# A change to a kernel

A Trainium2 kernel in raw Bass. Each change is traced through the code before it is run; then its result is given, and at the end why.

## The inputs

From the reference program:

~~~python
D_MODEL = 1024
BATCH = 1
SEQ = 1024
DEPTH = 2
DEC_BATCH = 1
DEC_SEQ = 32
PAST_LEN = 2048
CHUNK = 64
HEAD_DIM = 64
A_HEADS = 6
A_KV_HEADS = 2
A_GROUP = A_HEADS // A_KV_HEADS
WINDOW = 128
A_PAST_CHUNKS = WINDOW // CHUNK
B_HEADS = 5
B_PAST_CHUNKS = 8
B_REACH = B_PAST_CHUNKS * CHUNK
B_MAX_REL = 256
B_REL_SIZE = B_MAX_REL + CHUNK
C_HEADS = 5
C_QBLOCK = 128
FORGET_BIAS = 3.0
T5_BUCKETS = 32
T5_MAX_DIST = 128
D_FF = 4 * D_MODEL
ALPHA = (2 * DEPTH) ** 0.25
BETA = (8 * DEPTH) ** -0.25
LN_EPS = 1e-5
RMS_EPS = 1e-6
A_Q_W = A_HEADS * HEAD_DIM
A_KV_W = A_KV_HEADS * HEAD_DIM
B_W = B_HEADS * HEAD_DIM
C_W = C_HEADS * HEAD_DIM
IN_SIZES = (A_Q_W, A_KV_W, A_KV_W, B_W, B_W, B_W, C_W, C_W, C_W, C_HEADS)
IN_W = sum(IN_SIZES)
IN_SPLITS = tuple(sum(IN_SIZES[: i + 1]) for i in range(len(IN_SIZES) - 1))
kernel_name = "hybrid_streaming_encoder_step"
_drawn_inputs = setup_inputs
def setup_inputs(seed: int = 0) -> dict:
    key = jax.random.key(seed)
    ks = jax.random.split(key, 32)
    f32 = jnp.float32
    def nrm(k, shape, s=1.0):
        return s * jax.random.normal(k, shape, f32)
    la = min(WINDOW, PAST_LEN)
    lb = min(B_REACH, PAST_LEN)
    return {
        "x_prompt": nrm(ks[0], (BATCH, SEQ, D_MODEL)),
        "x_sample": nrm(ks[1], (DEC_BATCH, DEC_SEQ, D_MODEL)),
        "cache_a_k": nrm(ks[2], (DEPTH, DEC_BATCH, la, A_KV_HEADS, HEAD_DIM)),
        "cache_a_v": nrm(ks[3], (DEPTH, DEC_BATCH, la, A_KV_HEADS, HEAD_DIM)),
        "cache_b_k": nrm(ks[4], (DEPTH, DEC_BATCH, lb, B_HEADS, HEAD_DIM)),
        "cache_b_v": nrm(ks[5], (DEPTH, DEC_BATCH, lb, B_HEADS, HEAD_DIM)),
        "cache_c_k": nrm(ks[6], (DEPTH, DEC_BATCH, PAST_LEN, C_HEADS, HEAD_DIM)),
        "cache_c_v": nrm(ks[7], (DEPTH, DEC_BATCH, PAST_LEN, C_HEADS, HEAD_DIM)),
        "cache_c_lf": jax.nn.log_sigmoid(nrm(ks[8], (DEPTH, DEC_BATCH, PAST_LEN, C_HEADS)) + FORGET_BIAS),
        "c_prompt": nrm(ks[9], (BATCH, D_MODEL)),
        "c_sample": nrm(ks[10], (DEC_BATCH, D_MODEL)),
        "w_ada": nrm(ks[11], (DEPTH, D_MODEL, 6 * D_MODEL), D_MODEL ** -0.5),
        "b_ada": nrm(ks[12], (DEPTH, 6 * D_MODEL), 0.02),
        "w_in": nrm(ks[13], (DEPTH, D_MODEL, IN_W), D_MODEL ** -0.5),
        "a_sink": nrm(ks[14], (DEPTH, A_HEADS), 0.5),
        "t5_table": nrm(ks[15], (T5_BUCKETS, A_HEADS), 0.5),
        "b_rel": nrm(ks[16], (DEPTH, B_HEADS, B_REL_SIZE), 0.5),
        "b_f": FORGET_BIAS + nrm(ks[17], (DEPTH, C_HEADS), 0.5),
        "g_out": 1.0 + nrm(ks[18], (DEPTH, D_MODEL), 0.05),
        "w_out": nrm(ks[19], (DEPTH, D_MODEL, D_MODEL), BETA * D_MODEL ** -0.5),
        "ln1_g": 1.0 + nrm(ks[20], (DEPTH, D_MODEL), 0.05),
        "ln1_b": nrm(ks[21], (DEPTH, D_MODEL), 0.02),
        "w1": nrm(ks[22], (DEPTH, D_MODEL, D_FF), D_MODEL ** -0.5),
        "w2": nrm(ks[23], (DEPTH, D_FF, D_MODEL), BETA * D_FF ** -0.5),
        "ln2_g": 1.0 + nrm(ks[24], (DEPTH, D_MODEL), 0.05),
        "ln2_b": nrm(ks[25], (DEPTH, D_MODEL), 0.02),
    }
def setup_inputs(seed=0):
    import zlib
    import numpy as np
    out = dict(_drawn_inputs(seed))
    spreads = {}
    factors = {'cache_c_lf': 4.447, 'a_sink': 8.0, 'g_out': 3.925}
    for name, (base, spread) in spreads.items():
        noise = np.random.default_rng([zlib.crc32(name.encode()), seed]).standard_normal(out[name].shape)
        drawn = base * np.exp(spread * noise) if base else spread * noise
        out[name] = jnp.asarray(drawn.astype(out[name].dtype))
    for name, factor in factors.items():
        out[name] = (out[name] * factor).astype(out[name].dtype)
    return out
~~~

## The kernel

This version passes the check below. Parts that the changes do not touch are left out, as marked.

~~~python
import math
from contextlib import ExitStack
import numpy as np
import concourse.bass as bass
from concourse import mybir
F32 = mybir.dt.float32
F32R = mybir.dt.float32r
ALU = mybir.AluOpType
ACT = mybir.ActivationFunctionType
AX_X = mybir.AxisListType.X
P = 128
D = 1024
KT = D // P
DEPTH = 2
SEQ, DEC = 1024, 32
PAST = 2048
T = SEQ + DEC
NPT = SEQ // P
NTT = NPT + 1
NB = 352
HD = 64
AH, AKV, BH, CH = 6, 2, 5, 5
# ... lines 23 to 29 left out
FF = 4096
MLP_BLK = FF // 256
# ... lines 32 to 34 left out
ADA_B = 24
# ... lines 36 to 40 left out
VC = VF // V_CH
# ... lines 42 to 44 left out
def rows_of(t):
    return P if t < NPT else DEC
def build(nc, io):
# ... lines 48 to 53 left out
    scr_c = nc.dram_tensor("scr_condition", [2, D], F32, kind="Internal").ap()
# ... lines 55 to 65 left out
    def at(name, off, shape, dt=F32):
        assert sbase + off + size(shape) <= limit, (name, sbase + off + size(shape), limit)
        return nc.alloc_sbuf_tensor_at(name, shape, dt, offset=sbase + off)
    with ExitStack() as ctx:
# ... lines 70 to 76 left out
        ident = keep("ident", [P, P])
# ... lines 78 to 83 left out
        mods = keep("mods", [P, 48, 2])
# ... lines 85 to 92 left out
        rsb = keep("tile_rsqrt", [P, 5, 3 * NTT])
        mx = keep("row_max", [P, 4, 6])
        fig = at("row_figures", pos[0], [P, 7, NTT])
        nmx = keep("neg_max", [P, 2 * NPT])
        den = keep("denominator", [P, 2 * NPT])
        esk = keep("exp_sink", [P, 2 * NPT])
        rden = keep("inv_denominator", [P, 2 * NPT])
        W0 = pos[0]
        WB = 4 * VW
# ... lines 102 to 104 left out
        U0 = W0 + 6 * WB
        Q0 = U0 + 67584
        ada_w = [at(f"w_ada{s}", U0 + s * 8192, [P, CW]) for s in range(max(ADA_PE))]
        ada_a = [at(f"w_ada_a{s}", U0 + ADA_PE[0] * 8192 + s * 4096, [P, D]) for s in range(ADA_SLOTS)]
        c_rows = at("c_rows", Q0 + 8448, [P, 2, D])
# ... lines 110 to 117 stand in the diff
        wo_hi = w_hi + [at(f"w_out_hi{s}", Q0 + 8192 + 16384 * s, [P, CW], F32R) for s in range(2)]
        wo_lo = w_lo + [at(f"w_out_lo{s}", Q0 + 16384 + 16384 * s, [P, CW], F32R) for s in range(2)]
        x_all = at("row_tiles", Q0 + 40960, [P, NTT, D])
# ... lines 121 to 132 left out
        g_x, g_u, g_e, g_l = (at(f"gate_{n}", Z0 + 192 * i, [P, NTT, CH]) for i, n in enumerate("xuel"))
        turned = [at(f"turned_tile{s}", Q0 + 4096 * s, [P, SEQ]) for s in range(2)]
# ... lines 135 to 140 stand in the diff
        h_r = [at(f"h_relu{m}", H0 + 33792 + 4224 * m, [P, T]) for m in range(2)]
        v_hl = [at(f"v_parts{s}", U0 + 4096 * s, [P, NPT, 2, HD], F32R) for s in range(2)]
        A0 = U0 + 55296
# ... lines 144 to 174 left out
        sink_two = at("sink_of_two", Q0 + 75264, [2 * DEC, 3])
        psum = ctx.enter_context(nc.psum_tensor("psum", [P, 8, 512], F32))
        lin = [psum[:, 0:3, 0:NB], psum[:, 3:6, 0:NB]]
        wide = [psum[:, 2 * i:2 * i + 2, :].rearrange("p a b -> p (a b)") for i in range(4)]
        tr2 = [w.rearrange("p (b c) -> p b c", c=P) for w in wide]
        all_sems = []
        def S(name):
            s = sem(name)
            all_sems.append(s)
            return s
# ... lines 185 to 187 left out
        class Own:
            def __init__(self, eng, own):
                self.eng, self.own, self.count, self.last = eng, own, counts, None
            def did(self, ins, s=None):
                s = self.own if s is None else s
                ins.then_inc(s, 1)
                self.count[id(s)] = self.count.get(id(s), 0) + 1
                self.last = (s, self.count[id(s)])
            def settle(self):
                self.eng.wait_ge(*self.last)
# ... lines 198 to 204 left out
        ada_in = [sem(f"ada_loaded{s}") for s in range(ADA_SLOTS)]
# ... lines 206 to 213 stand in the diff
                ada_loads[s] += 1
                free = ada_begun + i - len(bufs) + 1 if i >= len(bufs) else 0
                plan.append((lw, m, bufs[s], ada_in[s], 16 * ada_loads[s], free))
# ... lines 217 to 219 left out
        def sp_conditions(sp, stage, l, first=0, last=None):
            for lw, m, buf, loaded, count, free in ada_tiles[stage, l][first:last]:
                if free:
                    sp.wait_ge(ada_used, free)
                sp.dma_start(buf[:], io["w_ada_t"][lw, m]).then_inc(loaded, 16)
        def conditions(own, plan, rows, products):
            for lw, m, buf, loaded, count, free in plan:
                own.eng.wait_ge(loaded, count)
                for c in range(2):
                    if own.last:
                        own.settle()
                    own.did(own.eng.tensor_tensor_reduce(products, buf[:], rows[:, c, :], 1.0, 0.0, ALU.mult, ALU.add,
                                                         mods[:, m, c:c + 1]))
                own.settle()
                own.eng.sem_inc(ada_used, 1)
        def add_bias(own, l, first, last, src, scales):
            for c in range(2):
                own.did(own.eng.tensor_tensor(mods[:, first:last, c], src[:, first:last, c], b_ada[:, l, first:last],
                                              ALU.add))
            if scales is not None:
                own.settle()
                own.did(own.eng.tensor_scalar(mods[:, scales:scales + 8, :], mods[:, scales:scales + 8, :], 1.0, None,
                                              ALU.add))
        raw_in = [S("weights_loaded0"), S("weights_loaded1")]
        raw_free, w_ready, w_used, pool_step = S("raw_free"), S("weights_split"), S("split_free"), S("pool_steps")
# ... lines 245 to 261 left out
        def sp_weights(sp, l, first, count):
            def load(n, s):
                sp.wait_ge(raw_free, n + 1)
                if width(n) == VW:
                    src = io["w_v"][l * V_CH + (n - K_CH)]
                elif isinstance(n, int) and n < K_CH:
                    src = io["w_all"][l * CHUNKS + n]
                else:
                    src = io["w_all"][l * CHUNKS + (n - V_CH)]
                sp.dma_start(raw[s][:, 0:width(n)], src).then_inc(raw_in[s], 16)
            if first < IN_CH:
                for n in range(first, first + count):
                    load(n, n % 2)
            else:
                pairs(sp, first, count, load)
# ... lines 277 to 304 left out
        def tile_stats(own, x, t, done=None):
# ... lines 306 to 313 left out
        def tile_roots(act, w, count, var_ready, log_done, root_ready):
# ... lines 315 to 317 left out
            act.activation(rsb[:, 2, 0:w], rsb[:, 1, 0:w], ACT.Exp, scale=-0.5).then_inc(root_ready, 1)
# ... lines 319 to 328 left out
        def tile_figures(own, eps, count, var_ready, root_ready, done):
            own.settle()
            own.did(own.eng.tensor_scalar(rsb[:, 0, 0:NTT], mvb[:, :, 1], eps, None, ALU.add), var_ready)
            refine_tiles(own, NTT, count, root_ready, None)
# ... lines 333 to 339 stand in the diff
            mm.then_inc(t_turned, 1)
# ... lines 341 to 348 stand in the diff
                    depth(k - 1)
        def turned_project(pe, use, n, s, done):
            def depth(k):
                if k == 0:
                    pe.wait_ge(w_ready, n + 1)
                for m in range(2):
                    c = 256 * k + P * m
                    for b in range(3):
                        for w, a in ((w_hi, u_hi), (w_lo, u_hi), (w_hi, u_lo)):
                            mm = pe.matmul(lin[m][:, b, :], w[s][:, c:c + P], a[:, k, b * NB:(b + 1) * NB],
                                           start=(k == 0 and w is w_hi and a is u_hi), stop=(k == KT - 1 and a is u_lo))
                    if k == KT - 1:
                        mm.then_inc(done, 1)
            turned_feed(pe, use, depth)
        def read_turned_rows(act, use, scale, shift, between=None):
# ... lines 364 to 375 left out
        def split_turned_rows(own, use, scale, shift):
# ... lines 377 to 394 left out
            for k in range(KT):
# ... lines 396 to 399 left out
                dve.tensor_tensor(lo, turned[k % 2][:], hi.bitcast(F32), ALU.subtract).then_inc(t_lo, 1)
        def turn(pe, dst, src, r, done):
            for k in range(KT):
                mm = pe.transpose(dst[:, k, 0:r], src[0:r, k * P:(k + 1) * P], ident[0:r, 0:r])
            mm.then_inc(done, 1)
        t_turned, t_read, t_lo = S("rows_turned"), S("turned_rows_read"), S("turned_rows_low")
        r_var, r_log, r_root, dve_step = S("rows_var"), S("rows_log"), S("rows_root"), S("dve_steps")
# ... lines 407 to 410 left out
                                              S("b_cache_rows_stored"))
# ... lines 412 to 418 stand in the diff
        d_kb, d_qb, d_pool, d_mask, d_sc, d_lg, d_nm, d_ex, d_es = (
# ... lines 420 to 426 left out
        e_kev = [S("e_cache_read_even"), S("e_cache_read_odd")]
        e_ldc, e_ldv = S("e_long_cache_loaded"), S("e_long_values_loaded")
        e_two = S("e_queries_of_two")
        e_bias = [S("e_bias0"), S("e_bias1")]
        e_sc, e_lg, e_nm, e_ex, e_es = S("e_scores"), S("e_logits"), S("e_negmax"), S("e_probs"), S("e_sink")
# ... lines 432 to 435 left out
        f_rms_act = S("f_normed_act")
        f_figures, f_rms_bc, f_sq = S("f_figures"), S("f_normed_bc"), S("f_squares")
        f_rms = S("f_normed")
        f_ln, f_gp, f_gate = S("f_ln_loaded"), S("f_gate_rows"), S("f_gate_read")
        f_var, f_root, f_fig, f_yn, f_x1, f_sum, f_xn = (S("f_variances"), S("f_roots"), S("f_row_figures"), S("f_sum_normed"),
                                                         S("f_x1"), S("f_second_sums"), S("f_x1_normed"))
# ... lines 442 to 448 stand in the diff
        i_read = S("i_turned_read")
        heads = []
        for h in range(AH):
            heads.append(("a", h, h % 3, h // 3, 0, HD * (h // 3), HD * h))
        for h in range(BH):
            heads.append(("b", h, 3 + h // 2, h % 2, 1 + h // 2, 128 + HD * h, 384 + HD * h))
# ... lines 455 to 461 stand in the diff
                r = rows_of(t)
                x = x_all[0:r, t, :]
                eng.tensor_scalar(x, x, rsb[0:r, 4, t:t + 1], rsb[0:r, 3, t:t + 1], ALU.mult, ALU.add).then_inc(done, 1)
        def norm_rows_act(act, tiles, done):
            for t in tiles:
                r = rows_of(t)
                x = x_all[0:r, t, :]
                act.activation(x, x, ACT.Identity, bias=rsb[0:r, 3, t:t + 1], scale=rsb[0:r, 4, t:t + 1]).then_inc(done, 1)
        def sp_chunks(sp, l):
            for s in range(ADA_PE[l]):
                sp.dma_start(ada_w[s][:], io["w_ada_k"][l, s]).then_inc(ada_ch[min(s, ADA_PE[0])], 16)
# ... lines 473 to 596 left out
        for l in range(DEPTH):
# ... lines 598 to 627 left out
            with nc.Block() as block:
                @block.sync
                def _(sp):
                    sp.dma_start(r_x[:], io["cache_lf_rows"][l]).then_inc(b_rld, 16)
                    for name, keep_rows in (("a", WIN - DEC), ("b", REACH - DEC)):
                        for kv in "kv":
                            sp.dma_start(io[f"s_{name}_{kv}"][l, 0, 0:keep_rows].rearrange("t h d -> t (h d)"),
# ... lines 635 to 640 stand in the diff
                        r = rows_of(t)
                        for g, c0, w, row in cache_parts(t):
                            dst = io[("p_" if t < NPT else "s_") + f"{g}_{kv}"][l, 0, row:row + r]
                            sp.dma_start(dst.rearrange("t h d -> t (h d)"), src[0:r, c0:c0 + w]).then_inc(done, 16)
# ... lines 645 to 648 left out
                    if l == 0:
                        for h in range(AH):
                            sp.dma_start(scr_a[h:h + 1].rearrange("a (q n) -> a q n", n=EXT_A),
                                         row_a[h:h + 1, :].rearrange("a (q n) -> a q n", q=1).broadcast_to([1, P, EXT_A]))\
                                .then_inc(b_bias, 16)
                    for h in range(l * BH, (l + 1) * BH):
# ... lines 655 to 666 stand in the diff
# ... lines 667 to 674 left out
                    sp.dma_start(io["lf_rows"][l], f_lf[:]).then_inc(b_fout, 16)
# ... lines 676 to 747 left out
                def _(act):
# ... lines 749 to 775 left out
                    for j in range(NTT * V_CH):
# ... lines 777 to 780 left out
                        act.activation(v_tok[0:rows_of(t), t, n * VC:(n + 1) * VC], psum[0:rows_of(t), j % 6, 0:VC],
                                       ACT.Copy).then_inc(b_ev, 1)
                        if t >= 1:
                            sums(8 * n + 18 + t - 1, 8 * n + 18 + t)
                    for q in range(Q_TILES):
# ... lines 786 to 788 left out
                        if q == 0:
                            act.wait_ge(b_gdve, 5)
                            act.activation(g_e[:], g_u[:], ACT.Exp, scale=-1.0).then_inc(b_gact, 1)
# ... lines 792 to 794 left out
                            act.activation(g_u[:], g_l[:], ACT.Exp, scale=-1.0).then_inc(b_gact, 1)
                @block.vector
# ... lines 797 to 802 stand in the diff
                                                   ALU.mult, ALU.add))
                    dve.wait_ge(b_small, 1)
# ... lines 805 to 810 stand in the diff
                        if t >= 1:
                            dve.wait_ge(b_kout, stores_to(t))
                        for half in range(2):
# ... lines 814 to 819 stand in the diff
                    own.settle()
                    dve.wait_ge(b_ev, V_EV)
                    bias = b_f[:].rearrange("p (t h) -> p t h", t=1)
# ... lines 823 to 866 left out
            with nc.Block() as block:
# ... lines 868 to 1058 left out
                def _(dve):
# ... lines 1060 to 1117 left out
                    for k in range(LAST + 4):
# ... lines 1119 to 1121 left out
                            split_probs(k - 2)
# ... lines 1123 to 1133 stand in the diff
                return [(0, w + DEC)] if g != "c" else [(0, 1024), (1024, 1024), (w, DEC)]
# ... lines 1135 to 1147 left out
            KEY_BANK = (5, 7)
# ... lines 1149 to 1152 left out
            with nc.Block() as block:
# ... lines 1154 to 1188 left out
                def _(pe):
                    def turn_keys(g):
                        srcs = key_turns[g][1]
                        if g >= 2:
                            pe.wait_ge(e_kev[g % 2], g // 2)
                        r = srcs[0].shape[1]
                        for b, src in enumerate(srcs):
                            mm = pe.transpose(psum[0:r, KEY_BANK[g % 2], b * P:(b + 1) * P], src, ident[:])
                        mm.then_inc(e_ktr, 1)
# ... lines 1198 to 1222 left out
                    def turn_probs(n):
# ... lines 1224 to 1230 left out
                        pe.transpose(new_probs(n), lg_s[n % 2][0:r, nb * P:nb * P + DEC], ident[0:r, 0:r]).then_inc(e_tr, 1)
                    def attend(n):
# ... lines 1233 to 1237 left out
                        if n >= 1:
                            pe.wait_ge(e_out, sum(len(items_s[q][1]) for q in range(n)))
# ... lines 1240 to 1245 left out
                            .then_inc(e_pv, 1)
# ... lines 1247 to 1270 stand in the diff
                def _(act):
                    load_tables(act)
                    def keys_out(g):
                        dst, src = read_keys(g)
                        act.wait_ge(e_ktr, g + 1)
                        act.activation(dst, src, ACT.Copy).then_inc(e_kev[0], 1)
                    def probs(n):
# ... lines 1278 to 1282 left out
                            act.wait_ge(e_den, n - 3)
# ... lines 1284 to 1290 stand in the diff
                        if n >= 2:
                            act.wait_ge(e_pv, n - 1)
                        act.wait_ge(e_tr, n + 1)
                        act.activation(pt_s[n % 2][:, 0:nb, 0:r],
# ... lines 1295 to 1305 stand in the diff
                            read_turned(k - 1)
                @block.vector
                def _(dve):
                    own = Own(dve, dve_step)
                    def keys_out(g):
                        dst, src = read_keys(g)
                        dve.wait_ge(e_ktr, g + 1)
                        dve.tensor_copy(dst, src).then_inc(e_kev[1], 1)
                    def logits(n):
# ... lines 1315 to 1334 left out
                        top = mx[0:r, n % 4, 0:1]
                        if len(cs) > 1:
# ... lines 1337 to 1343 stand in the diff
                        r = rows_s(n)
# ... lines 1345 to 1351 stand in the diff
                        own.settle()
# ... lines 1353 to 1363 left out
                    for i in range(2):
# ... lines 1365 to 1375 stand in the diff
                            head_out(k - 2)
# ... lines 1377 to 1382 stand in the diff
                    for t in range(NTT):
# ... lines 1384 to 1416 stand in the diff
                    for t in range(NTT):
                        r = rows_of(t)
# ... lines 1419 to 1425 left out
                def _(pe):
                    def gate_rows(c, r, out):
                        for k in range(KT):
                            mm = pe.matmul(out[0:r, k * P:(k + 1) * P], mods[:, 16 + k, c:c + 1].broadcast_to([P, r]), ident[:],
                                           start=True, stop=True)
                        mm.then_inc(f_gp, 1)
                    def depth(t, k, half):
                        r = rows_of(t)
                        c = D * (k % 2) + 512 * half
                        for w, u in ((wo_hi, u_hi), (wo_lo, u_hi), (wo_hi, u_lo)):
                            mm = pe.matmul(bank_pair(t)[0:r, 512 * half:512 * half + 512], u[:, k, t * P:t * P + r],
                                           w[k // 2][:, c:c + 512], start=(k == 0 and w is wo_hi and u is u_hi),
# ... lines 1438 to 1446 stand in the diff
                        if k % 2 == 0:
                            pe.wait_ge(w_ready, IN_CH + k // 2 + 1)
                        for t in range(3):
                            for half in range(2):
# ... lines 1451 to 1457 stand in the diff
                        for half in range(2):
                            for k in range(KT):
                                mm = depth(t, k, half)
                        mm.then_inc(f_mm, 1)
                @block.scalar
                def _(act):
                    load_tables(act)
                    act.wait_ge(f_gp, 1)
                    act.activation(gate_p[:], wide[0], ACT.Copy).then_inc(f_gate, 1)
                    act.wait_ge(f_sq, 1)
                    for t in range(NTT):
# ... lines 1469 to 1472 left out
                        act.activation(junk_a[0:r, 0:w], x_all[0:r, t, 0:w], ACT.Square,
# ... lines 1474 to 1483 stand in the diff
                    act.activation(gate_s[:], wide[3][0:DEC, :], ACT.Copy).then_inc(f_gate, 1)
                    own = Own(act, act_step)
# ... lines 1486 to 1517 left out
                def _(dve):
# ... lines 1519 to 1531 left out
                    own.did(dve.tensor_scalar(squares[:, :, 0:1], squares[:, :, 0:1], 1.0 / GROUPS[0][1], RMS_EPS,
                                              ALU.mult, ALU.add))
                    own.settle()
# ... lines 1535 to 1555 stand in the diff
                        own.settle()
                        own.did(dve.scalar_tensor_tensor(x, x, ALPHA, out, ALU.mult, ALU.add), f_ev)
# ... lines 1558 to 1561 left out
                    def refine(t, count, minus_mean):
                        r = rows_of(t)
                        v, r0, shift, scale = (fig[0:r, i, t:t + 1] for i in (0, 2, 3, 4))
# ... lines 1565 to 1571 left out
                        if minus_mean is None:
                            ins = dve.scalar_tensor_tensor(shift, mvb[0:r, t, 0:1], -1.0, scale, ALU.mult, ALU.mult)
# ... lines 1574 to 1586 stand in the diff
                            t = k - 1
                            r = rows_of(t)
                            dve.wait_ge(f_sum, t + 1)
# ... lines 1590 to 1607 stand in the diff
                def _(sp):
                    sp_weights(sp, l, UP0 + 1, 1)
# ... lines 1610 to 1647 left out
                def _(act):
# ... lines 1649 to 1652 left out
                    def up(i, s, n, g, par, first):
                        for m in range(2):
# ... lines 1655 to 1661 left out
                            act.activation(h_hi[par][:, m, :], h_r[m][:], ACT.Copy).then_inc(h_hid, 1)
                    mlp(act, up, lambda *a: None)
                @block.vector
                def _(dve):
                    def square(i, m, first):
                        dve.wait_ge(h_ev[m], 2 if first else 5 * i - 2)
                        dve.tensor_tensor(h_r[m][:], h_r[m][:], h_r[m][:], ALU.mult).then_inc(h_sqd, 1)
# ... lines 1669 to 1671 left out
                    def down(i, s, n, g, par, last):
                        for m in range(KT):
                            dve.wait_ge(h_mm, g + (m + 1))
                            if m == KT - 1:
# ... lines 1676 to 1688 stand in the diff
                def _(sp):
                    sp.dma_start(ln_g[:], io["ln2_g"][bass.ds(l, 1), :].broadcast_to([P, D])).then_inc(i_ln, 16)
                    sp.dma_start(ln_b[:], io["ln2_b"][bass.ds(l, 1), :].broadcast_to([P, D])).then_inc(i_ln, 16)
                    for t in range(NTT):
                        r = rows_of(t)
                        sp.dma_start(x_all[0:r, t, :], scr_x1[t * P:t * P + r, :]).then_inc(row_x[t], 16)
                    if l + 1 < DEPTH:
                        sp_chunks(sp, l + 1)
                    for t in range(NTT):
                        r = rows_of(t)
                        sp.wait_ge(i_y[t % 2], t // 2 + 1)
                        sp.dma_start(x_rows(l + 1, t), x_all[0:r, t, :]).then_inc(f_st[t % 2], 16)
# ... lines 1701 to 1822 left out
    io, ins = {}, {}
# ... lines 1824 to 1826 left out
        io[name] = nc.dram_tensor(f"in_{name}", a.shape, mybir.dt.from_np(a.dtype), kind="ExternalInput").ap()
    for name, shape in _OUT_SHAPES.items():
        io[name] = nc.dram_tensor(f"out_{name}", shape, F32, kind="ExternalOutput").ap()
# ... lines 1830 to 1836 left out
~~~

## The check

Each version is built for the chip and then run in the instruction-level simulator with its race detector on. The run must end, and the outputs must be finite and agree with the reference within bounds. A version can fail by a data race, a semaphore race, a deadlock, NaN or inf, wrong values, a read of memory that it has not written, or a refusal by the build. The simulator fills memory that was never written with NaN and refuses most reads of bytes that still belong to an earlier tile. The race detector takes semaphore waits and drains, with what follows from them, as order. Queue order serves between TensorE's matmuls and transposes, except in the row-tile case below; on another engine it does not order a compute instruction's write after an earlier compute instruction's read, whatever the distance. It also counts as data races, when nothing orders them, two engines on one PSUM bank and 32-partition quadrant, reads included; two matmuls from different row tiles of one tiling mode into one bank and quadrant; and two Pool instructions in which different Q7 cores both read or both write the same 16 partitions, the cores being counted from each operand's start partition. A wait on an engine's compute instruction covers its earlier compute instructions. Most reads of SBUF or PSUM bytes last written under another tensor's name are refused, padding included.

## Change 1, to the kernel above

~~~diff
--- before.py
+++ after.py
@@ -110,8 +110,8 @@
         ada_junk = at("ada_products", Q0 + 16640, [P, D])
         ada_b = [at(f"w_ada_b{s}", Q0 + 16640 + s * 4096, [P, D]) for s in range(2)]
         ada_prod = [at(f"ada_products{s}", Q0 + 24832 + s * 4096, [P, D]) for s in range(2)]
-        c_rows_f = at("c_rows_f", Q0, [P, 2, D])
-        ada_f = [at(f"w_ada_f{s}", W0 + s * 4096, [P, D]) for s in range(2)]
+        ada_v = [at("w_ada_v", Q0, [P, D])]
+        ada_junk_v = at("ada_products_v", Q0 + 4096, [P, D])
         row_junk = at("row_products", W0 + WB, [P, D])
         gate_s = at("gate_sample", W0 + WB + 4096, [DEC, D])
         gate_p = at("gate_prompt", Q0 + 86016, [P, D])
@@ -135,6 +135,8 @@
         acc = at("acc_t", Q0 + 7168, [P, KT, T])
         ln_g = at("ln_gain", Q0 + 77824, [P, D])
         ln_b = at("ln_bias", Q0 + 81920, [P, D])
+        scaled_ident = [at(f"scaled_ident{g}", o, [P, NPT, P])
+                        for g, o in enumerate((U0 + 63360, Q0 + 77824, Q0 + 81920))]
         H0 = Q0 + 42240
         h_hi = [at(f"h_hi{s}", H0 + s * 16896, [P, 2, T], F32R) for s in range(2)]
         h_lo = [at(f"h_lo{s}", H0 + s * 16896 + 8448, [P, 2, T], F32R) for s in range(2)]
@@ -206,8 +208,8 @@
         ada_used, pro_c, pro_c_out = sem("ada_used"), sem("pro_condition"), sem("pro_condition_stored")
         ada_tiles, ada_total, ada_loads, ada_begun = {}, {}, [0] * ADA_SLOTS, 0
         for stage, l, tiles, bufs in (("A", 0, [(0, m) for m in range(2 * ADA_PE[0], 16)], ada_a),
-                                      ("F", 0, [(0, m) for m in range(16 + ADA_B, 48)], ada_f),
-                                      ("F", 1, [(1, m) for m in range(16 + ADA_B, 48)], ada_f)):
+                                      ("B", 0, [(0, m) for m in range(16 + ADA_B, 48)], ada_v),
+                                      ("B", 1, [(1, m) for m in range(16 + ADA_B, 48)], ada_v)):
             plan = []
             for i, (lw, m) in enumerate(tiles):
                 s = i % len(bufs)
@@ -333,7 +335,7 @@
             own.settle()
             own.did(own.eng.scalar_tensor_tensor(rsb[:, 3, 0:NTT], mvb[:, :, 0], -1.0, rsb[:, 4, 0:NTT],
                                                  ALU.mult, ALU.mult), done)
-        def turned_feed(pe, use, depth):
+        def turned_feed(pe, use, depth, turn_tiles=None):
             base = (KT + 1) * use
             for k in range(KT):
                 mm = pe.transpose(psum[:, 6, k * DEC:(k + 1) * DEC], x_all[0:DEC, NPT, k * P:(k + 1) * P], ident[0:DEC, 0:DEC])
@@ -341,8 +343,11 @@
             for k in range(KT + 1):
                 if k < KT:
                     pe.wait_ge(t_read, base + k + 1)
-                    for t in range(NPT):
-                        mm = pe.transpose(wide[3][:, t * P:(t + 1) * P], x_all[:, t, k * P:(k + 1) * P], ident[:])
+                    if turn_tiles is None:
+                        for t in range(NPT):
+                            mm = pe.transpose(wide[3][:, t * P:(t + 1) * P], x_all[:, t, k * P:(k + 1) * P], ident[:])
+                    else:
+                        mm = turn_tiles(k)
                     mm.then_inc(t_turned, 1)
                 if k >= 1:
                     pe.wait_ge(t_lo, base + k + 1)
@@ -412,7 +417,7 @@
         b_rld, b_rout, b_fout, b_small = S("b_cache_loaded"), S("b_cache_stored"), S("b_gates_stored"), S("b_small_matmuls")
         b_dve, b_gdve, b_gact, b_rows = S("b_dve"), S("b_gates_dve"), S("b_gates_act"), S("b_gate_rows")
         b_adl, b_prod, b_sum = [S("b_ada_loaded0"), S("b_ada_loaded1")], S("b_ada_products"), S("b_ada_sums")
-        b_c, f_c = S("b_condition_loaded"), S("f_condition_loaded")
+        b_c = S("b_condition_loaded")
         d_vh = S("d_v_parts")
         b_bias = S("b_bias_rows_repeated")
         d_bias, d_ost = ([S(f"d_{n}{s}") for s in range(2)] for n in ("bias_loaded", "o_stored"))
@@ -442,7 +447,6 @@
         f_st = [S("rows_stored_even"), S("rows_stored_odd")]
         act_step, pool_row = S("act_steps"), S("pool_rows")
         h_mm, h_ev = S("h_tile_done"), [S("h_tile_read0"), S("h_tile_read1")]
-        h_zero = S("h_zeroed")
         h_sqd, h_hid, h_rdy = S("h_squared"), S("h_high"), S("h_ready")
         i_ln, i_back, i_shift = S("i_ln_loaded"), S("i_turned"), S("i_shift")
         i_yn, i_gain, i_y = S("i_normed"), S("i_gained"), [S("i_rows_even"), S("i_rows_odd")]
@@ -455,7 +459,6 @@
         for h in range(CH):
             heads.append(("c", h, (704 + HD * h) // P, (h + 1) % 2, (448 + HD * h) // P, 448 + HD * h, 704 + HD * h))
         GROUPS = ((0, 384), (384, 320), (704, 320))
-        RMS_POOL, RMS_ACT = (0, 1, 2, 3, 4), (5, 6, 7, 8)
         NORM_DVE, NORM_ACT, NORM_POOL = (0, 3, 5, 8), (1, 4, 6), (2, 7)
         def norm_rows(eng, tiles, done):
             for t in tiles:
@@ -635,6 +638,7 @@
                                          io[f"cache_{name}_{kv}"][l, 0, DEC:DEC + keep_rows].rearrange("t h d -> t (h d)"))\
                                 .then_inc(b_out, 16)
                     if l > 0:
+                        sp.wait_ge(pro_c_out, 32)
                         for c in range(2):
                             sp.dma_start(c_rows[:, c, :], scr_c[c:c + 1, :].broadcast_to([P, D])).then_inc(b_c, 16)
                     def store(kv, t, src, done):
@@ -655,12 +659,19 @@
                         sp.dma_start(scr_b[h:h + 1].rearrange("a (q n) -> a q n", n=EXT_B),
                                      row_b[h:h + 1, :].rearrange("a (q n) -> a q n", q=1).broadcast_to([1, P, EXT_B]))\
                             .then_inc(b_bias, 16)
+                    sp.wait_ge(t_lo, KT + 1)
+                    sp_conditions(sp, "B", l, 0, 1)
                     sp.wait_ge(b_dve, R_STEPS)
                     sp.dma_start(scr_r[:, :], r_o[:]).then_inc(b_rout, 16)
-                    sp_weights(sp, l, 4, 2)
+                    sp_conditions(sp, "B", l, 1, 3)
+                    sp_weights(sp, l, 4, 1)
+                    sp_conditions(sp, "B", l, 3, 4)
+                    sp_weights(sp, l, 5, 1)
                     for t in range(3):
+                        sp_conditions(sp, "B", l, t + 4, t + 5)
                         store_k(t)
                     sp_weights(sp, l, 6, 1)
+                    sp_conditions(sp, "B", l, 7, 8)
                     for t in range(3, 6):
                         store_k(t)
                     sp_weights(sp, l, 7, 1)
@@ -797,6 +808,7 @@
                 def _(dve):
                     own = Own(dve, dve_step)
                     split_turned_rows(own, 0, 8, 0)
+                    plan_v = ada_tiles["B", l]
                     own = Own(dve, b_dve)
                     dve.wait_ge(b_rld, 16)
                     own.did(dve.tensor_tensor_scan(r_y[:, ::-1], one[:].broadcast_to([CROWS, P]), r_x[:, ::-1], 0.0,
@@ -805,6 +817,10 @@
                     own.did(dve.tensor_copy(r_o[:, P - 1:P], psum[0:CROWS, 7, 0:1]))
                     own.settle()
                     own.did(dve.tensor_scalar(r_o[:, 0:P - 1], r_y[:, 1:P], r_o[:, P - 1:P], None, ALU.add))
+                    own = Own(dve, dve_step)
+                    if l > 0:
+                        dve.wait_ge(b_c, 32)
+                    conditions(own, plan_v[0:3], c_rows, ada_junk_v[:])
                     dve.wait_ge(b_rout, 16)
                     for t in range(NTT):
                         r = rows_of(t)
@@ -814,6 +830,10 @@
                             dve.wait_ge(b_kt, 2 * t + half + 1)
                             dve.tensor_copy(k_st[0:r, 384 * half:384 * half + 384], psum[0:r, 6 + half, 0:384])\
                                 .then_inc(b_kev, 1)
+                        if t < 5:
+                            conditions(own, plan_v[t + 3:t + 4], c_rows, ada_junk_v[:])
+                    own.settle()
+                    add_bias(own, l, 16 + ADA_B, 48, mods, None)
                     own = Own(dve, b_gdve)
                     dve.wait_ge(b_kout, stored_k)
                     own.did(dve.memset(g_x[:], 0.0))
@@ -1123,11 +1143,10 @@
                         if k >= 4:
                             head_out(k - 4)
             cache_w = {"a": WIN, "b": REACH, "c": PAST}
-            items_s = [("a", (h, h + 3)) for h in range(3)] + [("b", (AH, AH + 1)), ("b", (AH + 2, AH + 3)), ("b", (AH + 4,)),
-                                                              ("c", (AH + BH,)), ("c", (AH + BH + 1, AH + BH + 2)),
-                                                              ("c", (AH + BH + 3, AH + BH + 4))]
+            items_s = [("c", (AH + BH,)), ("c", (AH + BH + 1, AH + BH + 2)), ("c", (AH + BH + 3, AH + BH + 4)),
+                       ("b", (AH, AH + 1)), ("b", (AH + 2, AH + 3)), ("b", (AH + 4,))] + [("a", (h, h + 3)) for h in range(3)]
             NI = len(items_s)
-            FIRST_C = 6
+            FIRST_A = 6
             def chunks(n):
                 g = items_s[n][0]
                 w = cache_w[g]
@@ -1247,24 +1266,20 @@
                     pe.wait_ge(e_ld, 64)
                     for g in range(4):
                         turn_keys(g)
-                    pe.wait_ge(e_kev[0], 2)
-                    pe.wait_ge(e_kev[1], 2)
-                    pe.wait_ge(e_two, 1)
                     pe.wait_ge(e_ldc, 16)
                     pe.wait_ge(e_zero, 1)
+                    for g in range(4, NKT):
+                        turn_keys(g)
+                    pe.wait_ge(e_two, 1)
+                    pe.wait_ge(e_kev[0], NKT // 2)
+                    pe.wait_ge(e_kev[1], NKT // 2)
                     for k in range(NI + 2):
-                        if k == FIRST_C:
-                            pe.wait_ge(e_kev[0], NKT // 2)
-                            pe.wait_ge(e_kev[1], NKT // 2)
                         if k < NI:
                             scores(k)
-                        if k < FIRST_C:
-                            turn_keys(4 + 2 * k)
-                            turn_keys(5 + 2 * k)
                         if 1 <= k <= NI:
                             turn_probs(k - 1)
                         if k >= 2:
-                            if k - 2 == FIRST_C:
+                            if k == 2:
                                 pe.wait_ge(e_ldv, 16)
                             attend(k - 2)
                 @block.scalar
@@ -1284,7 +1299,7 @@
                         act.activation(lg_s[n % 2][0:r, 0:w], lg_s[n % 2][0:r, 0:w], ACT.Exp, bias=nmx[0:r, c],
                                        accum_out=den[0:r, c]).then_inc(e_ex, 1)
                         if g == "a":
-                            act.activation(esk[0:r, c], sink_two[0:r, n:n + 1], ACT.Exp, bias=nmx[0:r, c]).then_inc(e_es, 1)
+                            act.activation(esk[0:r, c], sink_two[0:r, n - FIRST_A:n - FIRST_A + 1], ACT.Exp, bias=nmx[0:r, c]).then_inc(e_es, 1)
                     def read_turned(n):
                         r, nb = rows_s(n), cache_w[items_s[n][0]] // P
                         new = psum[0:DEC, 7, 0:r] if nb == 16 else psum[0:DEC, 4, nb * 64:nb * 64 + r]
@@ -1295,11 +1310,9 @@
                                        wide[2][:, 0:nb * 64].rearrange("p (b c) -> p b c", c=64)[:, :, 0:r],
                                        ACT.Copy).then_inc(e_ev, 1)
                         act.activation(pt_s[n % 2][0:DEC, 16, 0:r], new, ACT.Copy).then_inc(e_ev, 1)
-                    keys_out(0)
-                    keys_out(2)
+                    for g in range(0, NKT, 2):
+                        keys_out(g)
                     for k in range(NI + 1):
-                        if k < FIRST_C:
-                            keys_out(4 + 2 * k)
                         if k < NI:
                             probs(k)
                         if k >= 1:
@@ -1337,7 +1350,7 @@
                             own.did(dve.tensor_reduce(mx[0:r, n % 4, 5:6], mx[0:r, n % 4, 0:len(cs)], AX_X, ALU.max))
                             own.settle()
                             top = mx[0:r, n % 4, 5:6]
-                        own.did(dve.tensor_scalar(nmx[0:r, n % 4:n % 4 + 1], top, sink_two[0:r, n:n + 1] if g == "a" else top,
+                        own.did(dve.tensor_scalar(nmx[0:r, n % 4:n % 4 + 1], top, sink_two[0:r, n - FIRST_A:n - FIRST_A + 1] if g == "a" else top,
                                                   -1.0, ALU.max, ALU.mult), e_nm)
                     def head_out(n):
                         g, two = items_s[n]
@@ -1345,7 +1358,7 @@
                         c = slice(n % 4, n % 4 + 1)
                         dve.wait_ge(e_ex, n + 1)
                         if g == "a":
-                            dve.wait_ge(e_es, n + 1)
+                            dve.wait_ge(e_es, n - FIRST_A + 1)
                             own.did(dve.tensor_tensor(den[0:r, c], den[0:r, c], esk[0:r, c], ALU.add))
                             own.settle()
                         own.did(dve.reciprocal(rden[0:r, c], den[0:r, c]), e_den)
@@ -1365,11 +1378,9 @@
                         own.did(dve.tensor_copy(sink_two[DEC * i:DEC * i + DEC, :], sink[DEC * i:DEC * i + DEC, 3 * i:3 * i + 3]))
                     own.settle()
                     dve.sem_inc(e_two, 1)
-                    keys_out(1)
-                    keys_out(3)
+                    for g in range(1, NKT, 2):
+                        keys_out(g)
                     for k in range(NI + 2):
-                        if k < FIRST_C:
-                            keys_out(5 + 2 * k)
                         if k < NI:
                             logits(k)
                         if k >= 2:
@@ -1377,6 +1388,9 @@
             UP0 = IN_CH + OUT_CH
             def bank_pair(t):
                 return wide[t % 3]
+            ident_rows = ident[:].rearrange("p (t c) -> p t c", t=1).broadcast_to([P, NPT, P])
+            def figure_columns(g, n):
+                return rsb[:, 4, 0:3 * NPT].rearrange("p (t g) -> p t g", g=3)[:, :, g:g + 1].broadcast_to([P, NPT, n])
             with nc.Block() as block:
                 @block.sync
                 def _(sp):
@@ -1384,33 +1398,23 @@
                         r = rows_of(t)
                         sp.dma_start(x_all[0:r, t, :], scr_o[t * P:t * P + r, :]).then_inc(row_x[t], 16)
                     sp_weights(sp, l, IN_CH + 2, OUT_CH - 2)
-                    sp.dma_start(ln_g[:], io["ln1_g"][bass.ds(l, 1), :].broadcast_to([P, D])).then_inc(f_ln, 16)
-                    sp.dma_start(ln_b[:], io["ln1_b"][bass.ds(l, 1), :].broadcast_to([P, D])).then_inc(f_ln, 16)
                     sp.wait_ge(t_turned, 2 * (KT + 1))
                     for t in range(NTT):
                         r = rows_of(t)
                         sp.dma_start(x_all[0:r, t, :], x_rows(l, t)).then_inc(row_x[t], 16)
-                    sp.wait_ge(t_lo, 2 * (KT + 1))
-                    sp.wait_ge(raw_free, UP0 + 2)
-                    sp.wait_ge(pro_c_out, 32)
-                    for c in range(2):
-                        sp.dma_start(c_rows_f[:, c, :], scr_c[c:c + 1, :].broadcast_to([P, D])).then_inc(f_c, 16)
-                    sp_conditions(sp, "F", l, 0, 2)
+                        if t == 2:
+                            sp.dma_start(ln_g[:], io["ln1_g"][bass.ds(l, 1), :].broadcast_to([P, D])).then_inc(f_ln, 16)
+                            sp.dma_start(ln_b[:], io["ln1_b"][bass.ds(l, 1), :].broadcast_to([P, D])).then_inc(f_ln, 16)
+                    sp_weights(sp, l, UP0, 1)
                     for t in range(NTT):
-                        sp_conditions(sp, "F", l, t + 2, t + 3)
                         r = rows_of(t)
                         sp.wait_ge(f_x1, t + 1)
                         sp.dma_start(scr_x1[t * P:t * P + r, :], x_all[0:r, t, :]).then_inc(f_st[t % 2], 16)
-                    sp.wait_ge(ada_used, ada_total["F", l])
-                    sp_weights(sp, l, UP0, 1)
                 @block.gpsimd
                 def _(pool):
                     own = Own(pool, pool_row)
                     pool.wait_ge(f_figures, 1)
-                    for t in RMS_POOL:
-                        r, w = rows_of(t), GROUPS[0][1]
-                        x = x_all[0:r, t, 0:w]
-                        pool.tensor_scalar(x, x, rsb[0:r, 4, 3 * t:3 * t + 1], None, ALU.mult).then_inc(f_rms, 1)
+                    pool.tensor_tensor(scaled_ident[2][:], ident_rows, figure_columns(2, P), ALU.mult).then_inc(f_rms, 1)
                     for j in (2, 3):
                         pool_split(pool, IN_CH + j, (IN_CH + j) % 2, wo_hi[j], wo_lo[j])
                     pool.wait_ge(f_ln, 32)
@@ -1438,9 +1442,21 @@
                                            stop=(k == KT - 1 and u is u_lo))
                         return mm
                     gate_rows(0, P, wide[0])
-                    pe.wait_ge(f_rms, len(RMS_POOL))
-                    pe.wait_ge(f_rms_act, len(RMS_ACT))
-                    pe.wait_ge(f_rms_bc, 2 * NTT)
+                    pe.wait_ge(f_rms_act, len(GROUPS))
+                    def turn_scaled(k):
+                        if k in (0, 3):
+                            pe.wait_ge(f_rms_bc, 1 + k // 3)
+                        if k == 5:
+                            pe.wait_ge(f_rms_bc, 4)
+                        if k == 6:
+                            pe.wait_ge(f_rms, 1)
+                        for t in range(NPT):
+                            out, x = wide[3][:, t * P:(t + 1) * P], x_all[:, t, k * P:(k + 1) * P]
+                            if k == 5:
+                                mm = pe.transpose(out, x, ident[:])
+                            else:
+                                mm = pe.matmul(out, x, scaled_ident[k // 3][:, t, :], start=True, stop=True)
+                        return mm
                     def first_three(k):
                         if k == 0:
                             pe.wait_ge(f_gate, 1)
@@ -1451,7 +1467,7 @@
                                 mm = depth(t, k, half)
                             if k == KT - 1:
                                 mm.then_inc(f_mm, 1)
-                    turned_feed(pe, 1, first_three)
+                    turned_feed(pe, 1, first_three, turn_scaled)
                     gate_rows(1, DEC, wide[3])
                     for t in range(3, NTT):
                         pe.wait_ge(f_ev, t - 2)
@@ -1474,10 +1490,9 @@
                                        accum_out=rsb[0:r, 0, 3 * t:3 * t + 1]).then_inc(f_sq, 1)
                     tile_roots(act, 3 * NTT, 2, r_var, r_log, r_root)
                     act.wait_ge(f_figures, 1)
-                    for t in RMS_ACT:
-                        r, w = rows_of(t), GROUPS[0][1]
-                        x = x_all[0:r, t, 0:w]
-                        act.activation(x, x, ACT.Copy, scale=rsb[0:r, 4, 3 * t:3 * t + 1]).then_inc(f_rms_act, 1)
+                    for g, (c0, w) in enumerate(GROUPS):
+                        x = x_all[0:DEC, NPT, c0:c0 + w]
+                        act.activation(x, x, ACT.Copy, scale=rsb[0:DEC, 4, 3 * NPT + g:3 * NPT + g + 1]).then_inc(f_rms_act, 1)
                     read_turned_rows(act, 1, g_out, None)
                     act.wait_ge(f_gp, 2)
                     act.wait_ge(raw_free, UP0 + 2)
@@ -1535,21 +1550,20 @@
                     own.did(dve.tensor_scalar(squares[:, :, 1:3], squares[:, :, 1:3], 1.0 / GROUPS[1][1], RMS_EPS,
                                               ALU.mult, ALU.add), r_var)
                     refine_tiles(own, 3 * NTT, 2, r_root, f_figures)
-                    def rms(t):
-                        for g, (c0, w) in tuple(enumerate(GROUPS))[1:]:
-                            r = rows_of(t)
-                            x = x_all[0:r, t, c0:c0 + w]
-                            own.did(dve.tensor_scalar(x, x, rsb[0:r, 4, 3 * t + g:3 * t + g + 1], None, ALU.mult), f_rms_bc)
                     own.settle()
-                    for t in range(NTT):
-                        rms(t)
+                    for g in range(2):
+                        own.did(dve.tensor_tensor(scaled_ident[g][:], ident_rows, figure_columns(g, P), ALU.mult), f_rms_bc)
+                    for g, c0 in ((1, 640), (2, 704)):
+                        x = x_all[:, 0:NPT, c0:c0 + HD]
+                        own.did(dve.tensor_tensor(x, x, figure_columns(g, HD), ALU.mult), f_rms_bc)
                     own.settle()
                     split_turned_rows(own, 1, g_out, None)
-                    dve.wait_ge(f_gate, 2)
                     def sum_rows(t):
                         r = rows_of(t)
                         out, x = bank_pair(t)[0:r, :], x_all[0:r, t, :]
                         gate = gate_p[:] if t < NPT else gate_s[:]
+                        if t == NPT:
+                            dve.wait_ge(f_gate, 2)
                         dve.wait_ge(f_mm, t + 1)
                         dve.wait_ge(row_x[t], 16 * (3 * l + 3))
                         own.did(dve.tensor_tensor(out, out, gate, ALU.mult))
@@ -1574,13 +1588,10 @@
                         else:
                             ins = dve.tensor_tensor(shift, minus_mean, scale, ALU.mult)
                         own.did(ins, f_fig)
-                    plan = ada_tiles["F", l]
-                    dve.wait_ge(f_c, 32)
                     for k in range(NTT + 1):
                         if k < NTT:
                             sum_rows(k)
                             refine(k, 2 * k + 1 - (k > 0), None)
-                            conditions(own, plan[k:k + 1], c_rows_f, wide[3])
                             if k == NTT - 1:
                                 dve.sem_inc(w_used, OUT_CH)
                         if k >= 1:
@@ -1590,18 +1601,16 @@
                             own.did(dve.tensor_scalar(fig[0:r, 0, t:t + 1], fig[0:r, 0, t:t + 1], 1.0 / D, LN_EPS,
                                                       ALU.mult, ALU.add), f_var)
                             refine(t, 2 * k + (k < NTT), fig[0:r, 6, t:t + 1])
-                    own.settle()
-                    add_bias(own, l, 16 + ADA_B, 48, mods, None)
             LASTN = UP0 + 2 * MLP_BLK - 1
             def mlp(eng, up, down):
                 up(0, UP0 % 2, UP0, 0, 0, True)
-                def step(i, par, first=False):
+                def step(i, par):
                     up(i, (UP0 + 1) % 2, 2 * i + (UP0 - 1), 10 * i - 8, par, False)
                     down(i - 1, UP0 % 2, 2 * i + UP0, 10 * i - 6, 1 - par, False)
+                step(1, 1)
                 with eng.Fori(0, (MLP_BLK - 2) // 2) as j:
                     for r in range(2):
-                        step(2 * j + (r + 1), (r + 1) % 2)
-                step(MLP_BLK - 1, (MLP_BLK - 1) % 2)
+                        step(2 * j + (r + 2), r)
                 down(MLP_BLK - 1, LASTN % 2, LASTN, 10 * MLP_BLK - 8, (MLP_BLK - 1) % 2, True)
             with nc.Block() as block:
                 @block.sync
@@ -1676,13 +1685,14 @@
                                 dve.sem_inc(w_used, 1)
                             for b0, b1, c0, c1, c in ((0, 2, 0, NB, 0), (2, 3, 0, SEQ - 2 * NB, 0), (2, 3, SEQ - 2 * NB, NB, 1)):
                                 a = acc[:, m, b0 * NB + c0:(b1 - 1) * NB + c1].rearrange("p (b c) -> p b c", b=b1 - b0)
-                                ins = dve.scalar_tensor_tensor(a, lin[m % 2][:, b0:b1, c0:c1], mods[:, 40 + m, c:c + 1], a,
-                                                               ALU.mult, ALU.add)
+                                y = lin[m % 2][:, b0:b1, c0:c1]
+                                if isinstance(i, int) and i == 0:
+                                    ins = dve.tensor_scalar(a, y, mods[:, 40 + m, c:c + 1], None, ALU.mult)
+                                else:
+                                    ins = dve.scalar_tensor_tensor(a, y, mods[:, 40 + m, c:c + 1], a, ALU.mult, ALU.add)
                             ins.then_inc(h_ev[m % 2], 1)
                     split_turned_rows(Own(dve, dve_step), 2, 32, 24)
                     dve.wait_ge(t_lo, 3 * (KT + 1))
-                    dve.memset(acc[:], 0.0).then_inc(h_zero, 1)
-                    dve.wait_ge(h_zero, 1)
                     mlp(dve, up, down)
             with nc.Block() as block:
                 @block.sync
~~~

### Trace

1. Hunks in order.
- Prologue buffers: `c_rows_f` and `ada_f` go; `ada_v` at Q0 and `ada_junk_v` at Q0+4096 come.
- `scaled_ident[0..2]`, 4096 bytes each, at U0+63360, Q0+77824, Q0+81920.
- The plan `ada_tiles["F", l]` becomes `["B", l]` with one buffer.
- `turned_feed` gets `turn_tiles`.
- `f_c`, `h_zero`, `RMS_*` go.
- Block B: SP loads eight tiles, DVE reduces them into `mods` 40..47 and adds the bias.
- Block E: items reordered with c first, all key turns hoisted, sink columns `n - FIRST_A`.
- Block F: row scaling becomes matmuls against scaled identities; loads reordered; `f_gate` 2 moves to t == NPT.
- MLP: loop peeled, first accumulation becomes a write, memset dropped.

2. Block B count. `range(16 + ADA_B, 48)` is 40..47, eight tiles. SP issues 0; 1,2; 3; then 4,5,6 in the t loop; then 7. DVE runs `plan_v[0:3]`, then `plan_v[t + 3:t + 4]` for t = 0..4, which is 3..7. Both total eight, and tile i ≥ 1 waits `ada_used` for i more than `ada_begun`, so the single slot is never overwritten before its reader settles.

3. Can SP and DVE lock? DVE needs tiles 0..2, then `b_rout`. SP sends `scr_r` before it waits for tile 0's release, and DVE has incremented `b_dve` to its end before `conditions`. At t=0 DVE copies both halves before asking for tile 3; SP has only `sp_weights(sp, l, 4, 1)` in front of it, which hangs on splits and PE use of chunk 0. SP t=0 waits for tile 3's use, which follows copies that `store_k(0)` needed anyway. At t=1 DVE waits for store 0, already issued, then tile 4. Last: tile 7 waits for tile 6 used at DVE t=3, which needs store 2, issued; DVE t=4 needs store 3, issued after tile 7. No cycle closes on printed lines.

4. Does `ada_v` land on live bytes? It covers `turned[0]`; `sp.wait_ge(t_lo, KT + 1)` puts it behind the last DVE reader. `ada_junk_v` covers `turned[1]`; the fresh `Own` has no `last`, but `wait_ge(loaded, count)` depends on the DMA, which depends on `t_lo`. Other B buffers, such as `k_st`, have unseen offsets. `c_rows` for l=1 is loaded after `pro_c_out` and DVE waits `b_c` 32.

5. Nothing in F read `mods` 40..47 besides the removed reduction; the printed reader is the MLP `down`, blocks later. `own.settle()` precedes `add_bias`. The order is kept.

6. Block F overlap of `scaled_ident[0]`. The U region is 67584 bytes, two 33792-byte [8,1056] tensors. The second's k=7 row starts at 33792 + 7*4224 = 63360, exactly the new address, and the identity ends at 67456. Question: do the decode columns, handled for all k first, hit it? Columns 1024..1055 of k=7 start at 63360 + 4096 = 67456, so they miss. The prompt part of k=7 is written after `t_turned` for k=7, and PE's k=0..2 matmuls are earlier. It holds.

7. `scaled_ident[1]` and `[2]` share bytes with `ln_g` and `ln_b`. Their loads now follow `sp.wait_ge(t_turned, 2 * (KT + 1))`, after PE's last use. `pool.wait_ge(f_ln, 32)` still has its two DMAs.

8. Mapping of scales. Groups cover 0..383, 384..703, 704..1023. `k // 3` gives group 0 for k=0,1,2, group 1 for 3,4, group 2 for 6,7. Tile 5 is 640..767; DVE scales 640..703 by group 1 and 704..767 by group 2, then PE transposes plainly. Waits on `f_rms_bc` are 1, 2 and 4 against four increments. Decode rows get three Act copies, matching `len(GROUPS)`.

9. Matmul form: `x.T @ diag(scale)` gives features by tokens, scaled by token, as the transpose did. Each has `start=True`; the Trainium skill's PSUM page says that clears bits over the bank, never data, and no group accumulates in banks 6 and 7. Both operands are F32 in SBUF, the output 128 columns. Stride-0 broadcasts start at partition 0, so the VectorE quadrant hazard is absent; Pool touches only SBUF.

10. Could DVE's in-place write of 640..767 race with an Act square read? DVE passes `r_root`, issued by Act after its squares. PE's earlier tiles read other columns.

11. The moved UP0 load is the serious suspicion: `row_junk` and `gate_s` sit at W0+WB, and the load no longer waits for all `f_x1`. Slot is UP0 % 2. K is 768 wide, three chunks; Q is 1024, four; OUT_CH is four. V is two or three chunks, its constants left out. With two, VC is at least 384, WB at least 12288, and 6*WB + 67584 + 90112 = 231424 bytes from W0, above 229376. With three, 6*8192 + 157696 = 206848 plus a little fits. So IN_CH is 10, UP0 14, slot 0. If `raw[0]` is at W0, as the former `ada_f` followed by this load suggests, the 8192 bytes end below W0+WB. `raw_free` UP0+1 covers the previous user of that slot.

12. Removing `conditions` from F's DVE loop also removes settles. After `refine(k)`, for k ≥ 1, the next DVE instruction on `fig` row 0 is for t=k-1 behind `f_sum`, which follows Act's wait on the figures. `sem_inc(w_used, OUT_CH)` follows `f_mm` NTT, so PE is finished. `gate_p` is covered since PE waited `f_gate` 1 before `f_mm`. `gate_s` has its wait at t == NPT. `wide[3]` no longer has a DVE product write.

13. Block E. Items 6..8 are a with sink columns 0..2 and `e_es` waits 1..3. PE turns all keys under `e_kev[g % 2] ≥ g // 2`, Act and DVE drain even and odd in order, DVE increments `e_two` first, so PE's later wait is met. `e_ldv` now gates k=2. Whether SP's long loads or bias loads wait for an item is in left-out lines; nothing printed shows it.

14. MLP: step 1 is peeled with par 1; j = 0..6 gives i = 2..15 with par 0,1; last down is 15. `down(0)` sees the int 0 and writes columns 0..703, 704..1023, 1024..1055, all 1056. Later accumulations are register-indexed or the int 15. Reuse of the same `acc` row is ordered through PE waiting on `h_ev` and DVE on `h_mm`. `acc` overlaps `turned[1]`, and the `t_lo` wait stays.

15. Weighing: no printed fault. The riskiest new access is `scaled_ident[0]` inside the split rows, closed by the decode columns beginning at 67456; next is the early UP0 load, closed by slot 0. Residual doubt rests on unseen SP lines of E and B's buffer offsets. The forecast is that the version passes.

Verdict before the run: it passes the check (chance of passing: 77 in 100).

### Result

The version passed the check. It also gave the right result on a Trainium2 chip.

## Why change 1 passed

A near version failed with a semaphore race:

~~~text
SemaphoreRace: The program ends on core 0 but no engine of the core is ordered after these semaphore increments. Wait for each on core 0 before the program ends (a plain Pool drain also waits for Pool's own DMAs):
  semaphore $134 pro_condition_stored: SP (I-229) (incremented it to 16), SP (I-230) (incremented it to 32)
~~~

From that version to this one:

~~~diff
--- before.py
+++ after.py
@@ -639,4 +639,5 @@
                                 .then_inc(b_out, 16)
                     if l > 0:
+                        sp.wait_ge(pro_c_out, 32)
                         for c in range(2):
                             sp.dma_start(c_rows[:, c, :], scr_c[c:c + 1, :].broadcast_to([P, D])).then_inc(b_c, 16)
~~~

The easiest break was at `pro_c_out`. The change drops `sp.wait_ge(pro_c_out, 32)` from the later block that used to load the condition rows. It keeps `c_rows` fed from `scr_c` in the earlier block when `l > 0`. The new `sp.wait_ge(pro_c_out, 32)` under `if l > 0:` takes over. `DEPTH` is 2, so it executes in layer 1, ahead of both `sp.dma_start(c_rows[:, c, :], scr_c[c:c + 1, :]...)` loads.

The near version differs by that one line. Its message names `pro_condition_stored`, which SP's two DMAs raise to 16 and then 32, and says that no engine is ordered after those increments when the program ends. The rule is the message's: wait for each of these DMA increments before the end. One wait for 32 covers both.

The same wait also orders the `scr_c` stores before the loads that read them. The DMA page says that a DMA reading what an earlier DMA wrote needs a wait on the first one's completion semaphore, since a shared queue does not order them. The message names no data race on `scr_c`. Whether some other path ordered those accesses in the near version is not shown, nor is any run of the near version on a chip.

The trace in hindsight. The forecast was right. Step 4 decided this point: it names `pro_c_out` before the `c_rows` load. It treats it only as read order and misses the increments left unwaited at program end. Step 5 is false in "besides the removed reduction": that reduction wrote `mods`; `add_bias` read it. Step 11 guesses chunk constants from left-out lines. Printed code closes it better: Act waits `raw_free` at `UP0 + 2`, the permit for load `UP0 + 1`, before writing `gate_s`, which likely places `gate_s` in the other slot. The recounted 63360, 67456, four `f_rms_bc` increments and i = 2..15 hold. The pass settles, for the checker, step 4's unseen offsets and step 13's unseen SP loads.

To carry over. When a change removes or moves the consumer of a DMA's result, check that the DMA's full semaphore count is still waited for: before any remaining read, by the engine that reads or issues the reading DMA (or through a chain of semaphores from an engine that waited), and before the program ends, by some engine (for Pool's own DMAs a plain Pool drain serves too).
